# A change to a kernel

A Trainium2 kernel in raw Bass. Each change is traced through the code before it is run; then its result is given, and at the end why.

## The inputs

From the reference program:

~~~python
D_MODEL = 1024
BATCH = 1
SEQ = 256
DEPTH = 2
HEAD_DIM = 64
D_MIX = D_MODEL
D_FF = 2752
EPS = 1e-6
NEG_INF = -1e30
BLOCK = 128
CONV_CH = D_MODEL // 2
CONV_WIDTH = 31
SWA_Q_HEADS = (D_MIX - CONV_CH) // HEAD_DIM
SWA_KV_HEADS = 2
SWA_GROUP = SWA_Q_HEADS // SWA_KV_HEADS
SWA_WINDOW = 128
EVEN_IN = 2 * CONV_CH + (SWA_Q_HEADS + 2 * SWA_KV_HEADS) * HEAD_DIM
DIL_HEADS = 8
DIL_PAIRS = ((128, 1), (512, 4), (2048, 16))
POOL_CH = D_MIX - DIL_HEADS * HEAD_DIM
POOL_SIZES = (2, 4, 8, 16)
POOL_GROUP = POOL_CH // len(POOL_SIZES)
ODD_IN = 3 * DIL_HEADS * HEAD_DIM + POOL_CH
N_EVEN = (DEPTH + 1) // 2
N_ODD = DEPTH // 2
MLA_HEADS = 4
MLA_Q_RANK = 256
MLA_KV_RANK = 128
MLA_NOPE = 64
MLA_ROPE = 32
MLA_V = 64
ROPE_THETA = 10000.0
CONV_WIDTH_2 = 256
CONV_K = 3
DSA_HEADS = 4
DSA_HEAD_DIM = 64
IDX_HEADS = 8
IDX_DIM = 32
DSA_TOPK_MAX = 256
GLA_HEADS = 4
GLA_DK = 32
GLA_DV = 64
GLA_GATE_RANK = 16
GLA_TAU = 16.0
GLA_CHUNK = 64
N_BRANCH = 4
BRANCH_WIDTH = 256
def setup_inputs(seed=0):
    out = dict(first_inputs(seed))
    for name, value in second_inputs(seed + 1).items():
        if name != "x":
            out[name + "_2"] = value
    return out
def setup_inputs(seed=0):
    import zlib
    import numpy as np
    out = dict(_drawn_inputs(seed))
    spreads = {}
    factors = {'ev_ln_b': 3.139,
     'ev_q_norm_g': 4.541,
     'ev_k_norm_g': 4.591,
     'ev_sinks': 5.369,
     'od_q_norm_g': 4.733,
     'od_k_norm_g': 5.153,
     'mla_q_norm_g_2': 8.0,
     'mla_kv_norm_g_2': 5.663,
     'gla_b_gate_2': 3.865,
     'gla_norm_g_2': 3.167}
    for name, (base, spread) in spreads.items():
        noise = np.random.default_rng([zlib.crc32(name.encode()), seed]).standard_normal(out[name].shape)
        drawn = base * np.exp(spread * noise) if base else spread * noise
        out[name] = __import__('jax').numpy.asarray(drawn.astype(out[name].dtype))
    for name, factor in factors.items():
        out[name] = (out[name] * factor).astype(out[name].dtype)
    return out
~~~

## The kernel

This version passes the check below. Parts that the changes do not touch are left out, as marked.

~~~python
import itertools
from contextlib import ExitStack
import numpy as np
import concourse.bass as bass
from concourse import mybir
F32 = mybir.dt.float32
F32R = mybir.dt.float32r
I32 = mybir.dt.int32
ALU = mybir.AluOpType
ACT = mybir.ActivationFunctionType
AX = mybir.AxisListType.X
D = 1024
KD = 8
S = 256
F1 = 2752
F2 = 2816
EPS = 1e-6
# ... lines 18 to 20 left out
NS = 6
NH = 4
CONV_W = 31
PE_TAPS = 11
PAD = 32
# ... lines 26 to 68 left out
X2 = [(1184, 512, 416), (1696, 512, 928), (2208, 440, 1440), (0, 416, 0)]
# ... lines 70 to 75 left out
    def then_inc(self, sem, n):
        return self
# ... lines 78 to 93 left out
    def inc(self, name, *steps, by=1):
        n = self.n[name] = self.n.get(name, 0) + by
        for s in steps:
            assert not self.final or self.value[s] == (name, n), s
            assert self.final or s not in self.value, s
            self.value[s] = (name, n)
        return self.sem(name), by
    def dma(self, name, *steps):
        return self.inc(name, *steps, by=16)
    def at(self, *step):
        if not self.final:
            return None, 1
        name, n = self.value[step]
        return self.sem(name), n
# ... lines 108 to 117 left out
        before, self.had[b] = self.had.get(b), user
        return b, before
    def take_pair(self, one, two):
        at = {b: n for n, b in enumerate(self.free)}
        b = min((b for b in at if b % 2 == 0 and b + 1 in at), key=lambda b: max(at[b], at[b + 1]))
        before = []
# ... lines 124 to 134 left out
def weave(gens, after=None):
    live, r = list(gens), 0
    while live:
        r += 1
        for item in list(live):
            if r >= item[0]:
                try:
                    next(item[1])
                except StopIteration:
                    live.remove(item)
        if live and after is not None:
            after()
def build(nc, A, out):
    ctx = ExitStack()
    with ctx:
        K = Count(nc, ctx)
        B = Banks()
        def sb(name, shape, dt=F32, c=ctx):
            return c.enter_context(nc.sbuf_tensor(name, shape, dt))
# ... lines 154 to 166 left out
        PS = ctx.enter_context(nc.psum_tensor("ps", [128, 8, 512], F32))
        def bk(*user):
            return PS[:, B.of[user], :]
# ... lines 170 to 177 left out
        st8 = sb("st8", [128, 16])
# ... lines 179 to 191 left out
        def both_tiles(name):
            o = CONSTS[name][0]
            return lambda t: cst[:, o + 128 * t:o + 128 * t + 128 * (t + 1)]
# ... lines 195 to 235 left out
        ev, od = A["ev_w_in"][0], A["od_w_in"][0]
# ... lines 237 to 242 left out
        def plan_even():
# ... lines 244 to 248 left out
                    plan_cols(ev, 1024, 512)
                    plan_cols(ev, 1536, 256)
            for r in (512, 768, 0, 256):
# ... lines 252 to 258 stand in the diff
            plan_cols(od, 1024, 512)
            for r in (512, 768, 0, 256):
                plan_rows(A["od_w_out"][0], [r, r + 128])
# ... lines 262 to 290 left out
        class Attend:
            def __init__(self, P, H, al, qT, kT, vN, mask, scale, dst, sink=None, mult=None, apart=False,
                         crossed=False):
# ... lines 294 to 299 left out
        class Even:
            def __init__(self, c):
# ... lines 302 to 309 left out
                self.sq = sb("ev_sqc", [128, 4, S], c=c)
                self.rs = sb("ev_rs", [128, S], c=c)
                self.th = [sb(f"ev_th{i}", [128, 2 * S], c=c) for i in range(2)]
                self.qkv = sb("ev_qkv", [128, 2, 768], c=c)
                self.qT = sb("ev_qT", [128, 4, S], c=c)
                self.kT = sb("ev_kT", [128, 1, S], c=c)
# ... lines 316 to 332 stand in the diff
        class Odd:
            def __init__(self, c):
                def al(shape, n=itertools.count()):
                    return sb(f"od_{next(n)}", shape, c=c)
# ... lines 337 to 343 left out
                self.qkv = sb("od_qkv", [128, 2, 1536], c=c)
                self.qT = sb("od_qT", [128, 4, S], c=c)
                self.kT = sb("od_kT", [128, 4, S], c=c)
                self.o = sb("od_o", [128, 2, 512], c=c)
                self.hq = sb("od_hq", [128, 2, 1024], c=c)
# ... lines 349 to 359 stand in the diff
            def __init__(self, l, g, c):
                P = self.P = f"m{l}"
                self.l, self.g, self.gl = l, g, 6 + l
# ... lines 363 to 379 left out
                qT, kT = self.dqT, self.dkT = al([128, 2, S]), al([128, 1, S])
# ... lines 381 to 430 left out
        def tensor_program(e):
# ... lines 432 to 516 left out
            def x_cols(g, c, n):
                ps = [room(("in", g, c, t)) for t in range(2)]
                nk = 4 if n <= 256 else 2
                for k0 in range(0, KD, nk):
                    u, *w = unit()
                    vh, vl = view(w[0], (nk, n)), view(w[1], (nk, n))
                    for kk in range(nk):
                        k = k0 + kk
                        h_ready(g, k)
                        for t in range(2):
                            sl = slice(t * 128, t * 128 + 128)
                            m = three(ps[t][:, 0:n], hTh[:, k, sl], hTl[:, k, sl], vh[:, kk, :], vl[:, kk, :],
                                      k == 0, k == KD - 1)
                            if k == KD - 1:
                                m.then_inc(*K.inc("prod", ("in mm", g, c, t), *([("used", u)] if t else [])))
                    if k0 + nk < KD:
                        m.then_inc(*K.inc("prod", ("used", u)))
                    yield
                for t in range(2):
                    done("in", g, c, t)
            def down(g, rows, ahead=0):
                ps = {}
                for t in range(2):
                    for n in range(2):
                        ps[t, n] = room(("dn", g, t, n))
                for k, (h, lo, sl, step) in enumerate(rows[0:len(rows) - ahead]):
                    u, wh, wl = unit()
                    e.wait_ge(*K.at(*step))
                    last = k + 1 == len(rows)
                    for n in range(2):
                        cols_n = slice(n * 512, n * 512 + 512)
                        for t in range(2):
                            ts = slice(t * 128, t * 128 + 128)
                            m = three(ps[t, n], h[sl, ts], lo[sl, ts], wh[sl, cols_n], wl[sl, cols_n], k == 0, last)
                            steps = [("dn", g, t, n)] if last else []
                            if t and n:
                                steps.append(("used", u))
                            if steps:
                                m.then_inc(*K.inc("prod", *steps))
                            if last:
                                done("dn", g, t, n)
                        yield
            def ffn(f):
# ... lines 560 to 596 left out
                for t in range(2):
                    ts = slice(t * 128, t * 128 + 128)
# ... lines 599 to 610 left out
            def heads_T(P, d, H, src):
                for h0 in range(0, H, 2):
                    ps = room((P, h0))
                    m = min(2, H - h0)
                    for j in range(m):
                        for t in range(2):
                            c = (2 * j + t) * 128
                            w = e.transpose(ps[0:d, c:c + 128], src(h0 + j, t), ident)
                    w.then_inc(*K.inc("hT", (P + " hT", h0)))
                    done(P, h0)
# ... lines 621 to 631 left out
            def attend(a):
                P, H = a.P, a.H
# ... lines 634 to 678 left out
            def even(m):
                g = m.g
                norm_T(g)
                def products():
# ... lines 683 to 718 left out
                    w.then_inc(*K.inc("hT", ("ev cw mm",)))
                    done("ev cw")
                def swa():
# ... lines 722 to 730 stand in the diff
                    transposed("swa", m.o, 4)
                def layer_norm():
                    ps = room(("ev mean",))
# ... lines 734 to 741 left out
                    e.wait_ge(*K.at("ev sq"))
# ... lines 743 to 754 left out
                    w.then_inc(*K.inc("ln_mm", ("ev rs mm",)))
                    done("ev rs")
                weave([(1, products()), (11, swa()), (27, down(g, m.rows)), (24, layer_norm())])
# ... lines 758 to 766 stand in the diff
                    for j0 in (0, 2):
                        two_tiles = tiles_in_turn(g, room(("od u", j0)), ("od u mm", j0))
                        next(two_tiles)
                        yield
                        next(two_tiles)
                        done("od u", j0)
                        yield
                    yield from x_cols(g, 1024, 512)
                    e.wait_ge(*K.at("od pooled"))
                    e.wait_ge(*K.at("par", g))
                    for k in range(4):
                        ps = room(("od pool", k))
                        e.matmul(ps[:, 0:256], m.pw[:, k, :], m.pl[:, k, :], start=True,
                                 stop=True).then_inc(*K.inc("pool", ("od pool mm", k)))
                        done("od pool", k)
                    yield
# ... lines 783 to 801 stand in the diff
                    transposed("dil", m.o, 4)
                weave([(1, dil()), (1, pool())])
            def mixer2(m):
                g, P, N = m.g, m.P, m.N
                norm_T(g)
                for _ in x_cols(g, *X2[0][0:2]):
# ... lines 808 to 857 left out
                def dsa():
# ... lines 859 to 869 left out
                    for t in range(2):
                        nk = 128 * (t + 1)
                        for h0 in (0, 2):
# ... lines 873 to 875 left out
                            for j in range(2):
                                for x in range(2):
                                    rows = slice(32 * (h0 + x), 32 * (h0 + x) + 32)
# ... lines 879 to 1020 left out
        def scalar_program(e):
            side = Side(e)
            def split():
# ... lines 1024 to 1031 left out
                e.activation(whi[u % NH][:, 0:n], stage[u % NS][:, 0:n], ACT.Copy).then_inc(*K.inc("hi", ("hi", u)))
            def catch_up():
# ... lines 1034 to 1036 left out
            def norm_T(f):
                g = f.g
                for k in range(KD):
# ... lines 1040 to 1042 left out
                    e.activation(hTh[:, k, :], bk("n", g, k)[:, 0:256], ACT.Copy,
                                 scale=gcol[:, k, f.gl:f.gl + 1]).then_inc(*K.inc("hTh", ("hTh", g, k)))
                catch_up()
                square(g)
            def square(g):
                for t in range(2):
                    for n in range(2) if g == 0 else (1,):
                        e.wait_ge(*K.at("x", g - 1, t, n))
                    if t:
                        e.wait_ge(*K.now("sq"))
                    e.activation(junk[:, :], xs[:, t, :], ACT.Square,
                                 accum_out=st8[:, t:t + 1]).then_inc(*K.inc("sq", *([("sq", g)] if t else [])))
            def x_cols(n):
# ... lines 1056 to 1067 stand in the diff
                    yield
                    side.due += 1
                    if k + 1 < len(rows):
                        yield
            def ffn(f):
                g = f.g
                norm_T(f)
                def silu(p):
                    s = f.sg[p % 2]
                    e.wait_ge(*K.at("scaled", g, p, "gate"))
# ... lines 1078 to 1083 left out
                def hidden(p):
                    s = f.sg[p % 2]
                    if f.odd and p == f.pairs - 1:
                        for j, sl in ((0, everyrow), (1, low)):
                            e.wait_ge(*K.at("mult", g, p, j))
                            e.activation(f.fh[sl, 2 * p + j, :], s[sl, j, 0:256], ACT.Copy).then_inc(
# ... lines 1090 to 1092 left out
                    e.activation(f.fh[:, 2 * p:2 * p + 2, :], s[:, :, 0:256], ACT.Copy).then_inc(
                        *K.inc("fh", ("fh", g, p, 0)))
                def second(p, part):
# ... lines 1096 to 1101 left out
                    e.activation(f.sg[p % 2][:, :, c:c + 256], PS[:, b:b + 2, 256:512], ACT.Copy).then_inc(
# ... lines 1103 to 1126 left out
            def heads_T(P, d, H, dst, scale=None):
                k = {} if scale is None else {"scale": scale}
                for h0 in range(0, H, 2):
                    m = min(2, H - h0)
                    e.wait_ge(*K.at(P + " hT", h0))
                    e.activation(dst[:, h0:h0 + m, :].rearrange("p h s -> p (h s)"), bk(P, h0)[0:d, 0:m * 256], ACT.Copy,
                                 **k).then_inc(*K.inc("heads", (P + " T", h0), ("ev", (P, h0))))
# ... lines 1134 to 1138 left out
            def head_norm(P, src, sq, after):
                for step in after:
                    e.wait_ge(*K.at(*step))
                e.activation(sq, src, ACT.Square).then_inc(*K.inc("hn_sq", (P, "hn sq")))
            def attend(a):
                P, H = a.P, a.H
                groups = [(t, h0) for t in range(2) for h0 in range(0, H, 2)]
                for turn in range(H + 3):
                    if 0 <= turn - 3 < H:
                        t, h0 = groups[turn - 3]
                        if h0 == H - 2 and a.sink is not None:
                            l = a.mx[:, 3, 8 * t:8 * t + H]
                            e.wait_ge(*K.at(P + " sink in", t))
                            e.activation(l, l, ACT.Exp).then_inc(*K.inc("exp", (P + " sink", t)))
                    if 0 <= turn - 2 < H:
# ... lines 1154 to 1158 left out
                        e.activation(a.pt[i % 2][:, 0:256 * (t + 1)], bk(P + " pT", i)[:, 0:256 * (t + 1)],
                                     ACT.Copy).then_inc(*K.inc("pt", (P + " pt", i), ("ev", (P + " pT", i))))
# ... lines 1161 to 1171 left out
            def even(m):
                g = m.g
                norm_T(m)
                def products():
                    for j0 in (0, 2):
                        for _ in range(4):
                            side.due += 1
                            yield
                        for j in range(2):
                            th = m.th[j][:, 256:512]
                            e.wait_ge(*K.at("ev u scaled", j0 + j))
# ... lines 1183 to 1191 stand in the diff
                        for k in range(PE_TAPS):
# ... lines 1193 to 1199 stand in the diff
                    e.activation(m.sq[:, :, :], m.acc[:, :, :], ACT.Square).then_inc(*K.inc("ln_sq", ("ev sq",)))
                    for _ in range(4):
                        yield
                    e.wait_ge(*K.at("ev normed"))
                    for j in range(4):
                        e.activation(m.sq[:, j, :], m.acc[:, j, :], ACT.Silu, scale=m.cw[:, j, 32:33],
                                     bias=m.cw[:, j, 33:34]).then_inc(*K.inc("ln_silu"))
# ... lines 1207 to 1214 stand in the diff
                    e.wait_ge(*K.at("par", g))
                    heads_T("ev q", 128, 4, m.qT, m.qg[:, 0:1])
                    heads_T("ev k", 128, 1, m.kT, m.qg[:, 1:2])
# ... lines 1218 to 1224 stand in the diff
                norm_T(m)
                def project(q):
                    yield from x_cols(512)
                    by_token(g, 512 * q, 512, lambda t: m.qkv[:, t, q * 512:(q + 1) * 512])
# ... lines 1229 to 1237 stand in the diff
                        yield
                        yield
                    yield from project(2)
                def finish():
                    for k in range(4):
                        e.wait_ge(*K.at("od pool mm", k))
                        e.activation(m.mh[:, 4 + k, :], bk("od pool", k)[:, 0:256], ACT.Copy,
                                     scale=m.psc[:, k:k + 1]).then_inc(*K.inc("pool_hi", ("od mh", k)))
# ... lines 1246 to 1261 stand in the diff
                g, P, N = m.g, m.P, m.N
                norm_T(m)
                def project(groups):
                    for c, n, at in groups:
                        yield from x_cols(n)
                        by_token(g, c, n, lambda t: m.nat[:, t, at:at + n], ts=(1,))
                weave([(1, project(X2[0:1]))], catch_up)
                weave([(1, project(X2[1:2]))], catch_up)
                def gates():
                    yield from project(X2[2:4])
                    e.wait_ge(*K.at("half", g))
                    for kind, n, h in FILL:
# ... lines 1274 to 1287 left out
                        for t in range(2):
                            user = ("in", g, 2648 + 1024 * n + 512 * h, t)
                            e.wait_ge(*K.at("in mm", *user[1:]))
                            e.activation(m.G[:, n, t, 512 * h:512 * h + 512], bk(*user), ACT.Tanh,
                                         scale=st8[:, 6 + t:7 + t]).then_inc(
# ... lines 1293 to 1310 left out
                def dsa():
# ... lines 1312 to 1318 left out
                    for t in range(2):
                        nk = 128 * (t + 1)
                        for h0 in (0, 2):
# ... lines 1322 to 1325 left out
                            e.activation(m.rl[:, :, 0:2 * nk], PS[:, b:b + 2, 0:2 * nk], ACT.Relu,
                                         scale=32.0 ** -0.5).then_inc(
# ... lines 1328 to 1380 left out
                def mla():
# ... lines 1382 to 1389 left out
                    for k in range(3):
                        gain = m.qng[:, k:k + 1] if k < 2 else m.kng[:, 0:1]
                        e.activation(m.cqT[:, k, :], bk(P, "cq", k // 2)[:, 256 * (k % 2):256 * (k % 2) + 256], ACT.Copy,
                                     scale=gain).then_inc(
# ... lines 1394 to 1430 left out
        def vector_program(e):
# ... lines 1432 to 1441 left out
            def catch_up():
# ... lines 1443 to 1471 left out
            def x_cols(n):
                for k0 in range(0, KD, 4 if n <= 256 else 2):
                    side.due += 1
                    yield
# ... lines 1476 to 1483 left out
            def down(g, rows, coef):
                for k in range(len(rows)):
                    for n in range(2):
                        if k + 1 == len(rows):
                            for t in range(2):
                                residual(g, coef, t, n)
                        if n and k + 2 < len(rows):
                            side.due += 1
                        if n == 0 or k + 1 < len(rows):
                            yield
                side.due += 2
            def ffn(f):
                g = f.g
                norm_T(f)
                def scaled(p, part):
                    s = f.sg[p % 2]
                    if f.odd and p == f.pairs - 1:
                        if part == "up":
                            users = ("up", g, p, 0), ("up", g, p, 1)
                            e.wait_ge(*K.at("up", g, p))
                            e.tensor_tensor(s[:, 0, :], bk(*users[0]), R2[:, :], ALU.mult).then_inc(*K.inc("ps_r"))
                            e.tensor_tensor(s[:, 1, 0:256], bk(*users[1])[:, 0:256], R2[:, 0:256], ALU.mult).then_inc(
                                *K.inc("ps_r", ("scaled", g, p, "gate"), *[("ev", u) for u in users]))
                        return
                    users = (part, g, p, 0), (part, g, p, 1)
                    b, c = B.of[users[0]], 0 if part == "gate" else 256
                    ss = s[:, :, c:c + 256]
                    e.wait_ge(*K.at("second", g, p, part))
                    e.tensor_tensor(ss, PS[:, b:b + 2, 0:256], ss, ALU.add).then_inc(
                        *K.inc("ps_r", *[("ev", u) for u in users]))
                    e.wait_ge(*K.now("ps_r"))
                    e.tensor_tensor(ss, ss, R22, ALU.mult).then_inc(*K.inc("ps_r", ("scaled", g, p, part)))
# ... lines 1516 to 1561 left out
            def finish():
# ... lines 1563 to 1575 left out
                e.tensor_scalar(st8[:, 9:10], st8[:, 1:2], 1.0 / D, EPS, ALU.mult, ALU.add).then_inc(*K.inc("ms"))
# ... lines 1577 to 1581 left out
                for n in range(2):
                    sl = slice(512 * n, 512 * n + 512)
                    stt(fin[:, 1, sl], xs[:, 1, sl], st8[:, 5:6], gfin[:, sl], ALU.mult, ALU.mult).then_inc(
                        *K.inc("final", ("final", 1 + n)))
            def rope_tables():
# ... lines 1587 to 1595 left out
                e.tensor_scalar(w[1][:, :, :], w[0][:, :, :], 1.0 / (2 * np.pi), magic, ALU.mult,
                                ALU.add).then_inc(*K.inc("angle"))
                e.wait_ge(*K.now("angle"))
                e.tensor_scalar(w[1][:, :, :], w[1][:, :, :], -magic, None, ALU.add).then_inc(*K.inc("angle"))
# ... lines 1600 to 1603 left out
                for k in (c1, c2, c3):
                    e.wait_ge(*K.now("angle"))
                    stt(w[0][:, :, :], w[1][:, :, :], -k, w[0][:, :, :], ALU.mult, ALU.add).then_inc(*K.inc("angle"))
# ... lines 1607 to 1616 left out
                e.tensor_scalar(w[3][:, :, :], w[2][:, :, :], -1.0, float(np.pi / 2), ALU.mult,
                                ALU.add).then_inc(*K.inc("angle", ("rope", "cos in")))
            def transposed(P, nk, dh, dl, *last):
                for k0 in range(0, nk, 2):
                    e.wait_ge(*K.at(P + " oT hi", k0))
                    e.tensor_tensor(flat(dl[:, k0:k0 + 2, :]), bk(P + " oT", k0)[:, 0:512],
# ... lines 1623 to 1639 stand in the diff
                        if h0 == H - 2:
                            c0 = t * 8
                            l, r = mx[:, 2, c0:c0 + H], mx[:, 3, c0:c0 + H]
                            if a.mult is None:
# ... lines 1644 to 1646 left out
                            if a.sink is not None:
                                e.tensor_tensor(r, a.sink[:, 0:H], mx[:, 1, c0:c0 + H],
                                                ALU.add).then_inc(*K.inc("att_sum", (P + " sink in", t)))
                                e.wait_ge(*K.at(P + " sink", t))
                                e.tensor_tensor(l, l, r, ALU.add).then_inc(*K.inc("att_sum"))
# ... lines 1652 to 1655 left out
                            if a.crossed:
                                o = a.dst[:, t, :].rearrange("p (j i e) -> p i j e", j=2, i=4)
                                src = bk(P + " o", t)[:, 0:512].rearrange("p (i j e) -> p i j e", i=4, j=2)
                                rr = r.rearrange("p (i j) -> p i j", i=4).unsqueeze(3).broadcast_to([128, 4, 2, 64])
                            else:
                                o = a.dst[:, t, :].rearrange("p (h e) -> p h e", h=H)
                                src = bk(P + " o", t)[:, 0:H * 64].rearrange("p (h e) -> p h e", h=H)
                                rr = r.unsqueeze(2).broadcast_to([128, H, 64])
                            e.tensor_tensor(o, src, rr, ALU.mult).then_inc(
# ... lines 1665 to 1675 left out
                    if turn < H:
# ... lines 1677 to 1679 left out
                        ps = bk(P + " sc", i)
                        ps = ps, bk(P + " sc 2", i) if a.apart else ps[:, 256:512]
                        e.wait_ge(*K.at(P + " sc mm", i))
                        if i >= 3:
# ... lines 1684 to 1690 stand in the diff
                        e.wait_ge(*K.now("att_mx"))
                        if a.sink is not None:
                            e.tensor_tensor(m0_, m0_, a.sink[:, h0:h0 + 2], ALU.max).then_inc(*K.inc("att_mx"))
# ... lines 1694 to 1696 left out
            def even(m):
                g = m.g
                norm_T(m)
                def products():
                    for j0 in (0, 2):
# ... lines 1702 to 1709 left out
                        for j in range(2):
# ... lines 1711 to 1716 left out
                            stt(m.u[:, k, PAD:], th[:, 256:512], 1.0, th[:, 0:256], ALU.add, ALU.mult).then_inc(
# ... lines 1718 to 1730 left out
                def conv():
# ... lines 1732 to 1740 left out
                    for jj in ((0, 1), (2, 3)):
                        e.wait_ge(*K.at("ev u", jj[1]))
                        for k in range(PE_TAPS, CONV_W):
                            for j in jj:
                                src = m.u[:, j, PAD - (CONV_W - 1) + k:][:, 0:S]
# ... lines 1746 to 1759 left out
                def layer_norm():
# ... lines 1761 to 1767 left out
                    e.tensor_scalar(m.vr[:, 0:2], bk("ev var")[:, 0:2], EPS, None, ALU.add).then_inc(
# ... lines 1769 to 1778 left out
                    e.tensor_tensor(m.acc[:, :, :], m.acc[:, :, :],
                                    m.rs[:, :].unsqueeze(1).broadcast_to([128, 4, 256]),
                                    ALU.mult).then_inc(*K.inc("ln", ("ev normed",)))
                    yield
                    e.wait_ge(*K.at("ev mh"))
# ... lines 1784 to 1803 stand in the diff
                    transposed("swa", 4, m.mh[:, 4:8, :], m.ml[:, 4:8, :])
                weave([(1, products()), (11, swa()), (5, conv()), (27, down(g, m.rows, 1.0)), (24, layer_norm())],
                      catch_up)
            def odd(m):
                g = m.g
# ... lines 1809 to 1822 stand in the diff
                    u, pl, w1 = m.u, m.pl, m.w1
                    for j0 in (0, 2):
                        side.due += 2
                        yield
                        e.wait_ge(*K.at("od u mm", j0))
                        e.tensor_tensor(u[:, j0:j0 + 2, 16:], two(bk("od u", j0)), R22, ALU.mult).then_inc(
# ... lines 1829 to 1832 left out
                    e.wait_ge(*K.at("od pad"))
                    src, k = u, 0
                    for step, n in ((1, 4), (2, 3), (4, 2), (8, 1)):
                        q, at = 4 - n, (0 if n == 4 else 3 - n)
                        e.tensor_tensor(pl[:, q, :], src[:, at, 16:], src[:, at, 16 - step:16 - step + S],
                                        ALU.add).then_inc(*K.inc("run"))
                        if n > 1:
                            dst = w1[k % 2]
                            e.tensor_tensor(dst[:, 4 - n:3, 16:], src[:, at + 1:, 16:],
                                            src[:, at + 1:, 16 - step:16 - step + S],
                                            ALU.add).then_inc(*K.inc("run"))
                            e.wait_ge(*K.now("run"))
                            src, k = dst, k + 1
# ... lines 1846 to 1856 left out
                    e.tensor_tensor(pl[:, :, 0:16], pl[:, :, 0:16], u[:, :, 16:32],
                                    ALU.subtract).then_inc(*K.inc("run", ("od pooled",)))
# ... lines 1859 to 1861 left out
                    for q in range(4):
                        e.wait_ge(*K.at("od mh", q))
                        stt(m.ml[:, 4 + q, :], bk("od pool", q)[:, 0:256], m.psc[:, q:q + 1],
                            m.mh[:, 4 + q, :].bitcast(F32), ALU.mult, ALU.subtract).then_inc(
                            *K.inc("pool_lo", ("ev", ("od pool", q)), *([("od ml",)] if q == 3 else [])))
# ... lines 1867 to 1882 stand in the diff
                g, P, N = m.g, m.P, m.N
                G = m.G
                norm_T(m)
                def project(groups):
                    for c, n, at in groups:
                        yield from x_cols(n)
                        e.wait_ge(*K.at("in mm", g, c, 0))
                        e.wait_ge(*K.at("rstd", g))
                        e.tensor_scalar(m.nat[:, 0, at:at + n], bk("in", g, c, 0)[:, 0:n], st8[:, 4:5], None,
                                        ALU.mult).then_inc(*K.inc("in_dve", ("in ev", g, c, 0), ("ev", ("in", g, c, 0))))
                weave([(1, project(X2[0:1]))], catch_up)
                diag(g)
                e.tensor_scalar(st8[:, 6:8], st8[:, 4:6], 0.5, None, ALU.mult).then_inc(*K.inc("half", ("half", g)))
                weave([(1, project(X2[1:2]))], catch_up)
                row(g)
                def gates():
                    yield from project(X2[2:4])
                    for kind, n, h in FILL:
# ... lines 1901 to 1917 left out
                        stt(gg, gg, 1.0, PS[:, b:b + 2, :], ALU.add, ALU.mult).then_inc(*K.inc("merge", *steps))
                        if n != 1:
                            e.wait_ge(*K.now("merge"))
                            e.wait_ge(*K.at(P, "acc", BEFORE[n], h))
                            e.tensor_tensor(o, o, gg, ALU.add).then_inc(*K.inc("merge", (P, "acc", n, h)))
# ... lines 1923 to 2012 left out
                def gla():
# ... lines 2014 to 2087 left out
                    def scaled(lev):
                        e.wait_ge(*K.at(P, "decay", lev))
                        if lev >= 3:
                            e.wait_ge(*K.at(P, "lev mm", lev - 2, 1))
                        e.tensor_tensor(m.kl[lev % 2], m.gk[:, :], e1[:, :], ALU.mult).then_inc(*K.inc("gla", (P, "kl", lev)))
                        e.tensor_tensor(m.ql[lev % 2], m.gq[:, :], e1[:, :], ALU.mult).then_inc(*K.inc("gla", (P, "ql", lev)))
                    for lev in range(7):
# ... lines 2095 to 2099 left out
                        mask = C("levels", 128 * lev, 128).bitcast(I32).unsqueeze(1).unsqueeze(1)
# ... lines 2101 to 2132 left out
                def mla():
# ... lines 2134 to 2170 left out
                    for dst, src in ((q4, v), (k4, k4s)):
                        e.tensor_tensor(dst[:, :, :, 64:80], src[0], src[1], ALU.subtract).then_inc(*K.inc("mla"))
                        e.tensor_tensor(dst[:, :, :, 80:96], src[2], src[3], ALU.add).then_inc(
# ... lines 2174 to 2182 left out
        def gpsimd_program(e):
            def root(o, a, n, step):
                e.tensor_tensor(o, a, phalf[:, 0:n], ALU.pow).then_inc(*K.inc("pow", step))
            def norm(g):
                e.wait_ge(*K.at("ms", g))
                root(st8[:, 4:6], st8[:, 2:4], 2, ("rstd", g))
            def head_norm(P, r, n):
                e.wait_ge(*K.at(P, "hn ms"))
                r = r.rearrange("p t h -> p (t h)")
                root(r, r, n, (P, "hn"))
# ... lines 2193 to 2199 stand in the diff
                norm(m.g)
# ... lines 2201 to 2207 stand in the diff
                norm(m.g)
                e.memset(m.uu[:, :, 0:2], 0.0).then_inc(*K.inc("pad", (P, "pad")))
                e.memset(m.qz[:, :, :], 0.0).then_inc(*K.inc("pad"))
                e.memset(m.gat[:, :, :, :], 0.0).then_inc(*K.inc("pad", (P, "pads")))
                head_norm(P + "cq", m.r1[:, :, :], 2)
# ... lines 2213 to 2217 left out
            for t in range(2):
                e.wait_ge(*K.at("ms", 10, t))
                root(st8[:, 4 + t:5 + t], st8[:, 2 + t:3 + t], 1, ("rstd", 10, t))
        def sync_program(e):
            def whole_x(g):
                e.wait_ge(*K.at("x", g - 1, 1, 1))
            def load(name, *parts, steps):
                for n, (o, src) in enumerate(parts):
                    e.dma_start(o, src, allow_slow_non_contiguous=True).then_inc(
# ... lines 2227 to 2262 left out
            def unit(u):
# ... lines 2264 to 2266 left out
                for i, (off, src, shape, *at) in enumerate(parts):
                    dst = stage[u % NS][:, off:off + shape[0] * shape[1]]
                    if len(src.shape) == 3:
                        dst = dst.rearrange("p (a b) -> p a b", a=shape[0])
                    for c in at:
                        dst = dst[:, :, c:c + src.shape[2]]
# ... lines 2273 to 2309 left out
def kernel(**inputs):
# ... lines 2311 to 2318 left out
    for name, a in given.items():
        a = _np.ascontiguousarray(a)
        arrays[f"in_{name}"] = a
        A[name] = nc.dram_tensor(f"in_{name}", a.shape, _mybir.dt.from_np(a.dtype), kind="ExternalInput").ap()
# ... lines 2323 to 2326 left out
~~~

## The check

Each version is built for the chip and then run in the instruction-level simulator with its race detector on. The run must end, and the outputs must be finite and agree with the reference within bounds. A version can fail by a data race, a semaphore race, a deadlock, NaN or inf, wrong values, a read of memory that it has not written, or a refusal by the build. The simulator fills memory that was never written with NaN and refuses most reads of bytes that still belong to an earlier tile.

## Change 1, to the kernel above

~~~diff
--- before.py
+++ after.py
@@ -252,7 +252,7 @@
                 plan_rows(A["ev_w_out"][0], [r, r + 128])
         def plan_odd():
             first.append(len(plan))
-            for c in (0, 512):
+            for c in (512, 0):
                 plan_cols(od, c, 512)
             for c in (1536, 1792):
                 plan_cols(od, c, 256)
@@ -316,17 +316,18 @@
                 self.o = sb("ev_o", [128, 2, 512], c=c)
                 self.cwr = sb("ev_cwr", [34, 512], c=c)
                 self.hq = sb("ev_hq", [128, 2, 640], c=c)
-                self.hr = sb("ev_hr", [128, 2, 10], c=c)
+                self.hr = sb("ev_hr", [128, 2, 8], c=c)
+                self.hk = sb("ev_hk", [128, 2, 2], c=c)
                 self.cw = sb("ev_cw", [128, 4, 34], c=c)
                 self.vr = sb("ev_vr", [128, 4], c=c)
                 self.qg = sb("ev_qg", [128, 2], c=c)
                 self.sk = sb("ev_sk", [128, 8], c=c)
                 self.skp = sb("ev_skp", [128, 8], c=c)
-                qkv, qT, kT = self.qkv, self.qT, self.kT
+                qkv, qT, kT, hr = self.qkv, self.qT, self.kT, self.hr
                 self.at = Attend("swa", 8, al, lambda h: qT[64 * (h % 2):64 * (h % 2) + 64, h // 2, :],
                                  lambda h: kT[64 * (h % 2):64 * (h % 2) + 64, 0, :],
                                  lambda kt, h: qkv[:, kt, 640 + (h % 2) * 64:704 + (h % 2) * 64],
-                                 both_tiles("swa"), 0.125, self.o, sink=self.skp, apart=True, crossed=True)
+                                 both_tiles("swa"), lambda t, h: hr[:, t, h:h + 1], self.o, sink=self.skp, apart=True, crossed=True)
                 self.rows = [(self.mh[:, 4 + k, :], self.ml[:, 4 + k, :], everyrow, ("swa oT", k // 2))
                              for k in range(4)]
                 self.rows += [(self.mh[:, k, :], self.ml[:, k, :], everyrow, ("ev ml",)) for k in range(4)]
@@ -349,11 +350,11 @@
                 self.hr = [sb(f"od_hr{i}", [128, 2, 8], c=c) for i in range(2)]
                 self.psc = sb("od_psc", [128, 4], c=c)
                 self.qg = sb("od_qg", [128, 2], c=c)
-                qkv, qT, kT = self.qkv, self.qT, self.kT
+                qkv, qT, kT, hr = self.qkv, self.qT, self.kT, self.hr[0]
                 self.at = Attend("dil", 8, al, lambda h: qT[64 * (h % 2):64 * (h % 2) + 64, h // 2, :],
                                  lambda h: kT[64 * (h % 2):64 * (h % 2) + 64, h // 2, :],
-                                 lambda kt, h: qkv[:, kt, 1024 + h * 64:1088 + h * 64], both_tiles("dil"), 0.125,
-                                 self.o, mult=both_tiles("mult"), apart=True)
+                                 lambda kt, h: qkv[:, kt, 1024 + h * 64:1088 + h * 64], both_tiles("dil"),
+                                 lambda t, h: hr[:, t, h:h + 1], self.o, mult=both_tiles("mult"), apart=True)
                 self.rows = [(self.mh[:, 4 + k, :], self.ml[:, 4 + k, :], everyrow, ("od ml",)) for k in range(4)]
                 self.rows += [(self.mh[:, k, :], self.ml[:, k, :], everyrow, ("dil oT", k // 2)) for k in range(4)]
         class Mixer2:
@@ -722,9 +723,11 @@
                     yield
                     yield
                     yield
-                    e.wait_ge(*K.at("ev scaled"))
-                    heads_T("ev q", 128, 4, lambda h, t: m.hq[:, t, h * 128:h * 128 + 128])
-                    heads_T("ev k", 128, 1, lambda h, t: m.hq[:, t, 512:640])
+                    for t in range(2):
+                        e.wait_ge(*K.at("in ev", g, 0, t))
+                    heads_T("ev q", 128, 4, lambda h, t: m.qkv[:, t, h * 128:h * 128 + 128])
+                    e.wait_ge(*K.at("ev k scaled"))
+                    heads_T("ev k", 128, 1, lambda h, t: m.qkv[:, t, 512:640])
                     yield
                     e.wait_ge(*K.at("ev k T", 0))
                     yield from attend(m.at)
@@ -758,9 +761,9 @@
             def odd(m):
                 g = m.g
                 norm_T(g)
+                for _ in x_cols(g, 512, 512):
+                    pass
                 for _ in x_cols(g, 0, 512):
-                    pass
-                for _ in x_cols(g, 512, 512):
                     pass
                 row(g)
                 def pool():
@@ -783,19 +786,20 @@
                     yield from down(g, m.rows)
                 def dil():
                     yield
-                    e.wait_ge(*K.at("od q scaled"))
-                    heads_T("od q", 128, 4, lambda h, t: m.qkv[:, t, h * 128:h * 128 + 128])
-                    yield
-                    yield
                     e.wait_ge(*K.at("od k scaled"))
                     heads_T("od k", 128, 4, lambda h, t: m.qkv[:, t, 512 + h * 128:640 + h * 128])
-                    yield
-                    yield
-                    e.wait_ge(*K.at("od k T", 2))
+                    for t in range(2):
+                        e.wait_ge(*K.at("in ev", g, 0, t))
+                    heads_T("od q", 128, 4, lambda h, t: m.qkv[:, t, h * 128:h * 128 + 128])
+                    yield
+                    yield
+                    e.wait_ge(*K.at("od q T", 2))
                     turns = attend(m.at)
                     for _ in range(3):
                         next(turns)
                         yield
+                    yield
+                    yield
                     for t in range(2):
                         e.wait_ge(*K.at("in ev", g, 1024, t))
                     yield from turns
@@ -1056,12 +1060,12 @@
                 for k0 in range(0, KD, 4 if n <= 256 else 2):
                     side.due += 1
                     yield
-            def by_token(g, c, n, dst, ts=(0, 1)):
+            def by_token(g, c, n, dst, ts=(0, 1), src=lambda ps: ps):
                 if c in (0, X2[0][0]):
                     e.wait_ge(*K.at("rstd", g))
                 for t in ts:
                     e.wait_ge(*K.at("in mm", g, c, t))
-                    e.activation(dst(t), bk("in", g, c, t)[:, 0:n], ACT.Copy, scale=st8[:, 4 + t:5 + t]).then_inc(
+                    e.activation(dst(t), src(bk("in", g, c, t)[:, 0:n]), ACT.Copy, scale=st8[:, 4 + t:5 + t]).then_inc(
                         *K.inc("in_act", ("in ev", g, c, t), ("ev", ("in", g, c, t))))
             def down(rows):
                 for k in range(len(rows)):
@@ -1183,9 +1187,11 @@
                             e.activation(th, th, ACT.Tanh, scale=0.5).then_inc(*K.inc("ev_tanh", ("ev tanh", j0 + j)))
                         if j0:
                             return
-                        for c, n in ((0, 512), (512, 256)):
-                            yield from x_cols(n)
-                            by_token(g, c, n, lambda t: m.qkv[:, t, c:c + n])
+                        yield from x_cols(512)
+                        by_token(g, 0, 512, lambda t: m.qkv[:, t, 0:512].rearrange("p (i j e) -> p j i e", i=4, j=2),
+                                 src=lambda ps: ps.rearrange("p (j i e) -> p j i e", j=2, i=4))
+                        yield from x_cols(256)
+                        by_token(g, 512, 256, lambda t: m.qkv[:, t, 512:768])
                 def diagonals():
                     e.wait_ge(*K.at("ev ch"))
                     for j in range(4):
@@ -1193,7 +1199,7 @@
                             w = e.activation(m.taps[:, j, k, :], ident, ACT.Copy, scale=m.cw[:, j, k:k + 1])
                             last = k % 6 == 5 or k + 1 == PE_TAPS
                             w.then_inc(*K.inc("tap", *([("ev tap", j, k // 6)] if last else [])))
-                            if last:
+                            if last or k % 3 == 2:
                                 yield
                 def layer_norm():
                     e.wait_ge(*K.at("ev centred"))
@@ -1207,8 +1213,10 @@
                     e.wait_ge(*K.now("ln_silu"))
                     e.activation(m.mh[:, 0:4, :], m.sq[:, :, :], ACT.Copy).then_inc(*K.inc("ln_silu", ("ev mh",)))
                 def swa():
-                    head_norm("ev", m.qkv[:, :, 0:640], m.hq[:, :, :],
-                              [("in ev", g, c, t) for c in (0, 512) for t in range(2)])
+                    head_norm("ev q", m.qkv[:, :, 0:512], m.hq[:, :, 0:512], [("in ev", g, 0, t) for t in range(2)])
+                    yield
+                    head_norm("ev k", m.qkv[:, :, 512:640], m.hq[:, :, 512:640],
+                              [("in ev", g, 512, t) for t in range(2)])
                     yield
                     yield
                     yield
@@ -1218,7 +1226,7 @@
                     yield
                     yield from attend(m.at)
                     transposed("swa", 4, m.mh[:, 4:8, :])
-                weave([(1, products()), (6, diagonals()), (11, swa()), (27, down(m.rows)), (24, layer_norm())],
+                weave([(1, products()), (10, swa()), (6, diagonals()), (27, down(m.rows)), (24, layer_norm())],
                       catch_up)
             def odd(m):
                 g = m.g
@@ -1229,9 +1237,9 @@
                 def norm(P, q):
                     sl = slice(512 * q, 512 * q + 512)
                     head_norm(P, m.qkv[:, :, sl], m.hq[:, :, sl], [("in ev", g, 512 * q, t) for t in range(2)])
+                weave([(1, project(1))], catch_up)
+                norm("od k", 1)
                 weave([(1, project(0))], catch_up)
-                norm("od q", 0)
-                weave([(1, project(1))], catch_up)
                 def pool():
                     for j0 in (0, 2):
                         side.due += 2
@@ -1246,16 +1254,20 @@
                     yield
                     yield from down(m.rows)
                 def dil():
-                    norm("od k", 1)
+                    norm("od q", 0)
                     yield
                     e.wait_ge(*K.at("par", g))
+                    heads_T("od k", 128, 4, m.kT, m.qg[:, 1:2])
                     heads_T("od q", 128, 4, m.qT, m.qg[:, 0:1])
                     yield
                     yield
-                    heads_T("od k", 128, 4, m.kT, m.qg[:, 1:2])
-                    yield
-                    yield
-                    yield from attend(m.at)
+                    turns = attend(m.at)
+                    for _ in range(3):
+                        next(turns)
+                        yield
+                    yield
+                    yield
+                    yield from turns
                     transposed("dil", 4, m.mh[:, 0:4, :])
                 weave([(1, pool()), (1, dil()), (9, finish())], catch_up)
             def mixer2(m):
@@ -1623,17 +1635,18 @@
                                     flat(dh[:, k0:k0 + 2, :]).bitcast(F32), ALU.subtract).then_inc(
                         *K.inc("oTl", (P + " oT", k0 // 2), ("ev", (P + " oT", k0)),
                                *(last if k0 + 2 == nk else ())))
-            def head_norm(P, sq, r, H, d):
+            def head_norm(P, sq, r, H, d, times=1.0):
                 e.wait_ge(*K.at(P, "hn sq"))
                 e.tensor_reduce(r, sq.rearrange("p t (h d) -> p t h d", h=H), AX, ALU.add).then_inc(*K.inc("hn"))
                 e.wait_ge(*K.now("hn"))
-                e.tensor_scalar(r, r, 1.0 / d, EPS, ALU.mult, ALU.add).then_inc(*K.inc("hn", (P, "hn ms")))
+                e.tensor_scalar(r, r, times / d, times * EPS, ALU.mult, ALU.add).then_inc(*K.inc("hn", (P, "hn ms")))
             def per_head(x, r, H):
                 return e.tensor_tensor(x, x, r.unsqueeze(2).broadcast_to([128, H, 64]), ALU.mult)
             def attend(a):
                 P, H = a.P, a.H
                 groups = [(t, h0) for t in range(2) for h0 in range(0, H, 2)]
                 mx = a.mx
+                scale = a.scale if callable(a.scale) else lambda t, h: a.scale
                 for turn in range(H + 3):
                     if 0 <= turn - 3 < H:
                         t, h0 = groups[turn - 3]
@@ -1684,7 +1697,7 @@
                             e.wait_ge(*K.at(P + " pT mm", i - 3))
                         for j in range(2):
                             e.tensor_tensor_reduce(out=a.sm[i % 3][:, j, 0:nk], in0=ps[j][:, 0:nk],
-                                                   in1=a.mask(t), scale=a.scale, scalar=-3e38, op0=ALU.add, op1=ALU.max,
+                                                   in1=a.mask(t), scale=scale(t, h0 + j), scalar=-3e38, op0=ALU.add, op1=ALU.max,
                                                    accum_out=mx[:, 0, c0 + j:c0 + j + 1]).then_inc(
                                 *K.inc("att_mx", *([("ev", (P + " sc", i)), ("ev", (P + " sc 2", i))] if j else [])))
                         m0_, m1_ = mx[:, 0, c0:c0 + 2], mx[:, 1, c0:c0 + 2]
@@ -1784,20 +1797,15 @@
                     e.tensor_tensor(m.ml[:, 0:4, :], m.sq[:, :, :], m.mh[:, 0:4, :].bitcast(F32),
                                     ALU.subtract).then_inc(*K.inc("ln", ("ev ml",)))
                 def swa():
-                    head_norm("ev", m.hq[:, :, :], m.hr[:, :, :], 10, 64)
-                    yield
-                    yield
-                    e.wait_ge(*K.at("ev", "hn"))
-                    shape = [128, 2, 4, 64]
-                    for t in range(2):
-                        e.tensor_tensor(m.hq[:, t, 0:512].rearrange("p (i j e) -> p j i e", i=4, j=2),
-                                        m.qkv[:, t, 0:512].rearrange("p (j i e) -> p j i e", j=2, i=4),
-                                        m.hr[:, t, 0:8].rearrange("p (j i) -> p j i", j=2).unsqueeze(3).broadcast_to(
-                                            shape), ALU.mult).then_inc(*K.inc("hn"))
-                    e.tensor_tensor(m.hq[:, :, 512:640].rearrange("p t (j e) -> p t j e", j=2),
-                                    m.qkv[:, :, 512:640].rearrange("p t (j e) -> p t j e", j=2),
-                                    m.hr[:, :, 8:10].unsqueeze(3).broadcast_to([128, 2, 2, 64]),
-                                    ALU.mult).then_inc(*K.inc("hn", ("ev scaled",)))
+                    head_norm("ev q", m.hq[:, :, 0:512], m.hr[:, :, :], 8, 64, 64.0)
+                    yield
+                    head_norm("ev k", m.hq[:, :, 512:640], m.hk[:, :, :], 2, 64)
+                    yield
+                    e.wait_ge(*K.at("ev k", "hn"))
+                    k = m.qkv[:, :, 512:640].rearrange("p t (j e) -> p t j e", j=2)
+                    e.tensor_tensor(k, k, m.hk[:, :, :].unsqueeze(3).broadcast_to([128, 2, 2, 64]),
+                                    ALU.mult).then_inc(*K.inc("hn", ("ev k scaled",)))
+                    e.wait_ge(*K.at("ev q", "hn"))
                     yield
                     yield
                     yield from attend(m.at)
@@ -1809,14 +1817,7 @@
                 norm_T(m)
                 weave([(1, x_cols(512))], catch_up)
                 diag(g)
-                def norm(P, q):
-                    head_norm(P, m.hq[:, :, 512 * q:512 * q + 512], m.hr[q][:, :, :], 8, 64)
-                def scaled(P, q):
-                    e.wait_ge(*K.at(P, "hn"))
-                    for t in range(2):
-                        x = m.qkv[:, t, 512 * q:512 * q + 512].rearrange("p (h e) -> p h e", h=8)
-                        per_head(x, m.hr[q][:, t, :], 8).then_inc(*K.inc("hn", *([(P + " scaled",)] if t else [])))
-                norm("od q", 0)
+                head_norm("od k", m.hq[:, :, 512:1024], m.hr[1][:, :, :], 8, 64)
                 weave([(1, x_cols(512))], catch_up)
                 row(g)
                 def pool():
@@ -1867,16 +1868,23 @@
                     yield
                     yield from down(g, m.rows, 1.0)
                 def dil():
-                    scaled("od q", 0)
-                    norm("od k", 1)
-                    yield
-                    yield
-                    scaled("od k", 1)
+                    e.wait_ge(*K.at("od k", "hn"))
+                    for t in range(2):
+                        k = m.qkv[:, t, 512:1024].rearrange("p (h e) -> p h e", h=8)
+                        per_head(k, m.hr[1][:, t, :], 8).then_inc(*K.inc("hn", *([("od k scaled",)] if t else [])))
+                    head_norm("od q", m.hq[:, :, 0:512], m.hr[0][:, :, :], 8, 64, 64.0)
                     yield
                     yield
                     yield
                     e.wait_ge(*K.at("consts", 1))
-                    yield from attend(m.at)
+                    e.wait_ge(*K.at("od q", "hn"))
+                    turns = attend(m.at)
+                    for _ in range(3):
+                        next(turns)
+                        yield
+                    yield
+                    yield
+                    yield from turns
                     transposed("dil", 4, m.mh[:, 0:4, :], m.ml[:, 0:4, :])
                 weave([(1, dil()), (1, pool())], catch_up)
             def mixer2(m):
@@ -2193,7 +2201,8 @@
             def even(m):
                 norm(m.g)
                 e.memset(m.u[:, :, 0:PAD], 0.0).then_inc(*K.inc("pad", ("ev pad",)))
-                head_norm("ev", m.hr[:, :, :], 20)
+                head_norm("ev q", m.hr[:, :, :], 16)
+                head_norm("ev k", m.hk[:, :, :], 4)
                 e.wait_ge(*K.at("ev var"))
                 root(m.vr[:, 2:4], m.vr[:, 0:2], 2, ("ev pow",))
             def odd(m):
@@ -2201,7 +2210,7 @@
                 e.memset(m.u[:, :, 0:16], 0.0).then_inc(*K.inc("pad"))
                 e.memset(m.w1[0][:, :, 0:16], 0.0).then_inc(*K.inc("pad"))
                 e.memset(m.w1[1][:, :, 0:16], 0.0).then_inc(*K.inc("pad", ("od pad",)))
-                for q in range(2):
+                for q in (1, 0):
                     head_norm(("od q", "od k")[q], m.hr[q][:, :, :], 16)
             def mixer2(m):
                 P = m.P
~~~

### Trace

1. Hunks in order.
- plan_odd: weight columns 512 planned before 0.
- Even: `hr` shrinks to [128,2,8], new `hk` [128,2,2]; swa scale becomes `hr[:, t, h:h+1]`.
- Odd: dil scale becomes `hr[0][:, t, h:h+1]`.
- PE swa: transposes read `qkv`, waiting on "in ev" (g,0,t) and "ev k scaled".
- PE odd: `x_cols` 512 then 0.
- PE dil: k transposed first, then q; wait "od q T",2; two yields moved.
- ACT `by_token`: `src` view; even q evacuated with permuted heads.
- ACT diagonals: more yields. ACT swa: two head_norms, starts at round 10.
- ACT odd and dil: k first; attend split.
- DVE `head_norm`: `times`; attend: callable scale.
- DVE swa, odd, dil: q scaling removed, k scaled in place.
- POOL: roots for "ev q" (16), "ev k" (4); odd order k, q.

2. Arithmetic. `times/d = 64/64 = 1`, `times*EPS = 64·EPS`. POOL raises to `phalf` (its value is left out; `root` yields "rstd"). (Σq² + 64·EPS)^-0.5 = (1/8)·(mean + EPS)^-0.5, which is rstd times the old 0.125. Scores have query tokens of tile t on partitions (`mx` is per t and head and scales `o[:, t, :]`), so the per-token factor is a [128,1] operand. The gain `qg` is per channel and is still applied in ACT `heads_T`. The two factors commute.

3. Mask under the scale. With `op0=ALU.add, scale=...`, either the sum (score + mask) is scaled or only the score is. In both forms a 0 entry stays 0, and a large negative entry times a positive factor stays negative. The "swa"/"dil" mask values are left out. If dil carried finite offsets, scaling them would matter, but multiplicity goes through the separate `mult=both_tiles("mult")`. The factor is about 1/(8·rms(q)), near the old 0.125 for unit-size q, and the printed lines show no overflow.

4. Head order, even. Is `hr[:, t, h]` the same head that `qT(h)` holds? ACT writes `qkv[:, t, 0:512]` viewed "(i j e) -> j i e" from PSUM viewed "(j i e) -> j i e". Original head j·4+i lands at block 2i+j, the same map the old DVE write applied to `hq`. ACT squares this permuted `qkv` into `hq[:, :, 0:512]` and DVE reduces with h=8, so `hr[h]` is block h.
- h=0: `qT[0:64, 0]`, columns 0:64, block 0, original head 0, kv 0.
- h=3: `qT[64:128, 1]`, columns 192:256, block 3, original head 5, kv 1.
- h=7: columns 448:512, original head 7, kv 1.
`scale(t, h0 + j)` indexes the same block. Odd has no permutation: `hr[0][h]` matches columns 64h.

5. Operands. The permuted activation has three free dims on each side, [2,4,64], all steps inside the row, fp32, PSUM to SBUF on ACT. `sq` for the reduce is `hq[:, :, 0:512]` as [128,2,8,64], split only on the last dim. POOL's `hk` "(t h)" is contiguous with 4 elements and `hr` has 16; both n match. The scale pointer is fp32 SBUF starting at partition 0, like `a.mask(t)`, so no quadrant mismatch arises. The Trainium skill ("DVE: scalar operands, raw-bit mode, write accounting and state across instructions") allows [P,1] pointer scalars and requires one dtype for two of them; here `scalar=-3e38` is an immediate. Whether the builder of `tensor_tensor_reduce` accepts an AP for `scale` is not in the printed lines, so this stays open.

6. Even chain, writers before readers.
- q: `by_token` write → "in ev"(0,t) → ACT square (waits, same engine) → "hn sq" → DVE reduce → `K.now("hn")` → tensor_scalar → "hn ms" → POOL root → ("ev q","hn") → DVE wait before attend. The `hr` read is closed by that wait.
- PE reads q after "in ev"(0,t). Only ACT's square also touches it, as a read.
- k in place: DVE's write to `qkv[:, :, 512:640]` follows ("ev k","hn"), which chains back to ACT's square of those bytes. PE waits "ev k scaled". V at 640:768 is disjoint.
- `hq` halves are disjoint, each written once.

7. Shared semaphores. "hn_sq" is raised only by ACT, "hn" by DVE, "pow" by POOL, each a FIFO queue per the Trainium skill ("PSUM — Partial Sum Buffer"). POOL order: "ev q", "ev k", "ev var". DVE emits q ms before k ms, matching it. POOL's cores drift, but the roots write disjoint tensors on their own partitions. Odd: POOL k then q, DVE k then q.

8. ACT weave, even. Products: rounds 1–4 yield; round 5 tanh, then the first `x_cols(512)` yield; rounds 6–8 three more; round 9 `by_token(0)` and the first `x_cols(256)` yield; round 10 second yield; round 11 `by_token(512)`. swa now starts at round 10: q square at round 10 (after round 9), k square at round 11. The list puts products before swa, so `by_token(512)` is emitted before the k square that waits on it. No self-wait. Three yields place `heads_T` at round 14, as before (11+3).

9. Cross-engine, even. PE swa reaches its transposes at round 14 if the three printed yields are its first. DVE: q reduce round 11, k reduce round 12, scale round 13, the old "ev scaled" round. Yield count stays four. ACT's round 10–11 squares need only "in mm" for c=0 and 512. DVE round 12 waits on ACT round 11, earlier than the old dependency's reach. Diagonals now yield at k=2,5,8,10, four per j, ending at round 21 instead of 13. The PE lines waiting on "ev tap" are left out. Tap j=1 is done by round 13, j=3 by round 21, while ACT attend starts at round 15. A PE tap wait placed ahead of score matmuls that ACT awaits earlier would cycle; the printed lines do not show one.

10. Odd order. Plan 512, 0 matches PE `x_cols` 512, 0 and ACT `project(1)`, `project(0)`. `by_token` waits "rstd" only `if c in (0, X2[0][0])`, and the first odd call now has c=512, reading `st8[:, 4+t]` written by POOL. Is that read ordered? Between lies ACT `norm_T`, which calls `square(g)` last; "sq" feeds "ms" and then "rstd", so rstd is produced after ACT's `norm_T` and concurrently with `x_cols`. `hTh` is scaled by `gcol` only, so PE's "in mm"(g,512,t) needs no rstd.

11. Other routes to that order. ACT before the call: `norm_T`, then `catch_up` splits ("hi") across four rounds, then the wait "in mm". PE's matmuls depend on DVE's `hTl` and weight lo halves. DVE waits on rstd evidently in `diag(g)`, which follows `weave([(1, x_cols(512))])` in odd; mixer2 needs the explicit `e.wait_ge(*K.at("rstd", g))` before its first use, and `by_token` carries that wait for exactly the first group of each block. PE's `row(g)`, which would follow `diag`, comes after both `x_cols`. So nothing DVE supplies to the first `x_cols` follows POOL's write on the printed lines. DVE `norm_T` and `catch_up` are left out. ACT's read of `st8[:, 4:6]` at c=512 and POOL's `root(st8[:, 4:6], ...)` stand unordered; the wait arrives only at `project(0)`.

12. Rest of odd. DVE k reduce waits on ACT's `norm("od k", 1)`, emitted before `project(0)`. k scale follows ("od k","hn"). PE waits "od q T",2, the last ACT `heads_T` increment, covering k by FIFO. `hr[0]` is read after ("od q","hn"). All three engines pause two rounds after three turns.

13. Weighing. First: the missing "rstd" wait at c=512 in odd, a write on POOL and a read on ACT with no printed edge. POOL probably finishes first in time, so values may be right, but the race detector should flag the pair. Below it: a build refusal of the AP scale, which would come earlier but has no printed support, and a cycle on the delayed taps. The forecast is a data race on `st8`.

Verdict before the run: it fails with a data race (chance of passing: 14 in 100).

### Result

The version failed with a data race.

~~~text
RaceCondition: Single-core race (core 0)
READ(st8) without proper synchronization with prior op WRITE(st8) which is Pool instruction #15, but this READ is only synchronized with Pool instructions through #14.
Prior Instruction I-17978 :  PL TensorTensor wait:S[s_ms]>=5 out=[dt.float32@st8_set+4:[[16, 128], [1, 2]]] in=[dt.float32@st8_set+2:[[16, 128], [1, 2]], dt.float32@phalf_set:[[32, 128], [1, 2]]] op=AluOpType.pow  update:S[s_pow]++1
Current Instruction I-12337 : ACT Activation wait:S[s_prod]>=238 out=[dt.float32@od_qkv_set+512:[[3072, 128], [1, 512]]] in=[dt.float32@ps_set+1024:[[4096, 128], [1, 512]], 0, dt.float32@st8_set+4:[[16, 128], [1, 1]], 0] func=ActivationFunctionType.Copy  update:S[s_in_act]++1
~~~

## Trying a fix

Steps 10, 11 and 13 found this fault. Pool instruction #15 is the pow writing `st8_set+4`; the ACT read scales `od_qkv_set+512` by it, holding Pool only through #14. A repair can wait for "rstd" at c=512 too, inside `by_token`, where that wait already lives.

~~~diff
--- before.py
+++ after.py
@@ -1062,5 +1062,5 @@
                     yield
             def by_token(g, c, n, dst, ts=(0, 1), src=lambda ps: ps):
-                if c in (0, X2[0][0]):
+                if c in (0, 512, X2[0][0]):
                     e.wait_ge(*K.at("rstd", g))
                 for t in ts:
~~~

The first odd evacuation now waits for Pool's root before either token tile is scaled. That root needs only the squares ACT issued in `norm_T` and DVE's mean, so no cycle is visible. In even the c=512 call repeats a satisfied wait. No count or space changes. The remaining risk is a later fault that this race hid, in the reordered odd attention, its bank order or its values. Chance of passing: 83 in 100.

The patched version passed the check.

The run confirms that the wait closes the pair on `st8` and that no second fault was hidden behind it; the patched version was not run on a chip. The patch cures the fault and keeps the whole change. In `even` the wait at c=512 only repeats one that ScalarE has already passed. The forecast's "needs only the squares ACT issued in `norm_T` and DVE's mean" rests on left-out VectorE lines.

## Why change 1 failed

The deciding rule is from the Trainium skill ("Trainium Architecture — The Big Picture"): engines run in parallel and are ordered only by semaphores. In `odd` the matmul chain behind "in mm" at c=512 carries no edge from GpSimd's root: `hTh` is scaled by `gcol`, not by rstd, and VectorE's `diag(g)` and PE's `row(g)` come only after the first `x_cols`.

Before the change the same guard sufficed because c=0 came first: ScalarE waited there, and the c=512 read followed on its queue.

On a chip a late root would let ScalarE scale these columns by the value left in `st8` by the previous norm; timing may hide this (not run).

The trace in hindsight. Step 10 decided it, and its finding holds.

Step 11 is false in "for exactly the first group of each block": c=0 also matches `X2[3]`, `(0, 416, 0)`, the last `X2` group that `mixer2` projects, so the wait fires there again. The finding is unaffected. Step 9 is too narrow in saying that the round 10–11 squares need only "in mm": they wait on "in ev", and the `by_token` call at c=0 that raises it first waits on "rstd".

Step 11 rested on left-out `diag`, `norm_T` and `catch_up`; the message confirms that no edge reaches Pool #15. Step 13's "POOL probably finishes first" was a guess. The patched version keeps the AP `scale` (step 5), the scaled mask (step 3) and the delayed taps (step 9): the build accepts them, values agree within the bounds and the simulator does not deadlock.

To carry over. When a change reorders calls to a shared helper, check every wait in it that is keyed on an argument value such as `c in (0, ...)`. The call that now comes first must still be ordered, by that wait or by another semaphore edge, after the other engine's write that it reads.
